# A change to a kernel

A Trainium2 kernel in raw Bass. Each change is traced through the code before it is run; then its result is given, and at the end why.

## The inputs

From the reference program:

~~~python
D_MODEL = 1024
BATCH = 1
SEQ = 1024
DEPTH = 2
N_HEADS = D_MODEL // 128
QK_NOPE_DIM = 64
QK_ROPE_DIM = 32
QK_HEAD_DIM = QK_NOPE_DIM + QK_ROPE_DIM
V_HEAD_DIM = 64
ATTN_WIDTH = N_HEADS * V_HEAD_DIM
Q_LORA_RANK = D_MODEL // 4
KV_LORA_RANK = D_MODEL // 4
ROPE_THETA = 10000.0
Q_BLOCK = 128
FOURIER_WIDTH = D_MODEL // 2
FOURIER_GROUP_DIM = 128
N_FOURIER_GROUPS = FOURIER_WIDTH // FOURIER_GROUP_DIM
N_BRANCHES = 2
NORM_EPS = 1e-6
IN_WIDTH = (Q_LORA_RANK + KV_LORA_RANK + QK_ROPE_DIM + ATTN_WIDTH
            + 2 * FOURIER_WIDTH + N_BRANCHES * D_MODEL)
DEPTH_2 = 1
D_MIX = D_MODEL
ATT_HEADS = 8
ATT_HEAD_DIM = 64
ATT_WIDTH = ATT_HEADS * ATT_HEAD_DIM
KV_LATENT = 128
IDX_HEADS = 8
IDX_DIM = 32
TOPK_MAX = 256
SSM_WIDTH = D_MIX - ATT_WIDTH
GROUP_CH = 16
N_GROUPS = SSM_WIDTH // GROUP_CH
STATE = 64
DT_MIN = 0.001
DT_MAX = 0.1
LN_EPS = 1e-5
RMS_EPS = 1e-6
DEEPNORM_ALPHA = (2 * DEPTH_2) ** 0.25
DEEPNORM_BETA = (8 * DEPTH_2) ** -0.25
def setup_inputs(seed=0):
    out = dict(first_inputs(seed))
    for name, value in second_inputs(seed + 1).items():
        if name != "x":
            out[name + "_2"] = value
    return out
def setup_inputs(seed=0):
    import zlib
    import numpy as np
    out = dict(_drawn_inputs(seed))
    spreads = {}
    factors = {'norm_g': 4.479,
     'q_latent_g': 8.0,
     'kv_latent_g': 8.0,
     'w_uq': 3.597,
     'w_ukv': 3.25,
     'q_head_g': 8.0,
     'k_head_g': 8.0,
     'w_attn_proj': 3.245,
     'b_merge': 8.0,
     'kv_norm_g_2': 8.0,
     'w_uk_2': 3.288,
     'w_uv_2': 2.678,
     'log_dt_2': 64.0,
     'a_re_2': 64.0,
     'a_im_2': 64.0,
     'b_re_2': 64.0,
     'b_im_2': 64.0,
     'c_re_2': 64.0,
     'c_im_2': 64.0,
     'b_glu_2': 64.0,
     'ln_b_2': 5.699}
    for name, (base, spread) in spreads.items():
        noise = np.random.default_rng([zlib.crc32(name.encode()), seed]).standard_normal(out[name].shape)
        drawn = base * np.exp(spread * noise) if base else spread * noise
        out[name] = __import__('jax').numpy.asarray(drawn.astype(out[name].dtype))
    for name, factor in factors.items():
        out[name] = (out[name] * factor).astype(out[name].dtype)
    return out
~~~

## The kernel

This version passes the check below. Parts that the changes do not touch are left out, as marked.

~~~python
from contextlib import ExitStack
import numpy as np
import concourse.bass as bass
from concourse import mybir
ALU = mybir.AluOpType
ACT = mybir.ActivationFunctionType
AX = mybir.AxisListType
F32 = mybir.dt.float32
F32R = mybir.dt.float32r
P = 128
S = 1024
D = 1024
NT = S // P
KD = D // P
L = 2
H = 8
QL = KVL = 256
NOPE, ROPE, VD = 64, 32, 64
# ... lines 19 to 29 left out
UNITS = H * NT
# ... lines 31 to 35 left out
W_SLOTS = 2
# ... lines 37 to 40 left out
IH, ID = 8, 32
TOPK = 256
CH, NG, NST = 16, 32, 64
# ... lines 44 to 46 left out
NPAIR = NG // 2
HP = NPAIR // 4
ALPHA = 2 ** 0.25
LN_EPS = 1e-5
MASKED = -3.0e38
TAKEN = -3.4e38
C2_C, C2_GA, C2_U, C2_GS = 512, 936, 1448, 1960
NIDX = C2_GA - C2_C
S5_LOADS = 4 + 2
LATE = [(3, 7)] + [(t, h) for t in (4, 5, 6) for h in (1, 3, 5, 6, 7)]
START = [("x", 0)] + [s for t in range(NT - 1) for s in (("x", t + 1), ("c", t))] + [("c", NT - 1)]
def start_banks(i):
    return (1 + 2 * i) % 8, (2 + 2 * i) % 8
def qk_steps(h):
    return [1, 2, 3, 5] if h == 1 else [NT * (h - 1) + n for n in (-1, 1, 3, 5)]
QK_TURNS = {u: (h, i) for h in range(1, H) for i, u in enumerate(qk_steps(h))}
class Banks:
    def __init__(self, full, free):
        self.full, self.free = full, free
        self.n = [1] * 8
    def count(self, b):
        return self.n[b]
    def take(self, b):
        self.n[b] += 1
        return self.n[b] - 1
# ... lines 72 to 74 left out
class Steps:
    def __init__(self, eng, sem):
        self.eng, self.sem, self.n = eng, sem, 0
# ... lines 78 to 82 left out
    def link(self, ins):
        self.done(ins)
        self.wait()
def build(nc, a, out):
    with ExitStack() as ctx:
        def sb(name, shape, dt=F32):
            return ctx.enter_context(nc.sbuf_tensor(name, shape, dt))
# ... lines 90 to 93 left out
        def sem(name):
            return ctx.enter_context(nc.semaphore(name))
        PS = ctx.enter_context(nc.psum_tensor("PS", [P, 8, 512], F32))
        hT, hHi = sb2("hT", "hHi", [P, KD, S])
        R0, uHi = sb2("R0", "uHi", [P, 8, 1024])
# ... lines 99 to 104 left out
        ident = sb("ident", [P, P])
# ... lines 106 to 125 left out
        rsum, rinv = sums[:, 0:UNITS], sums[:, UNITS:2 * UNITS]
# ... lines 127 to 138 left out
        r0 = R0[:, :, :].rearrange("p a b -> p (a b)")
# ... lines 140 to 167 left out
        r3a, r3b, r2b, hTf = flat(R3a), flat(R3b), flat(R2b), flat(hT)
        xT = hT
        sel, at = [], 0
        for t in range(NT):
            w = (t + 1) * P
            half, lo = (r2a, at) if t < 7 else (r2b, 0)
            sel.append(half[:, lo:lo + w])
            at += w
        c2 = r2b[:, 1024:2048].rearrange("p (t c) -> p t c", t=NT)
        c2T = r2b[:, 2048:3072]
# ... lines 178 to 185 left out
        UT = r0[:, 4096:8192].rearrange("p (g c) -> p g c", g=NG)
        yT = r0[:, 4096:8192].rearrange("p (k s) -> p k s", k=4)
# ... lines 188 to 193 left out
        CT = flat(u_mid).rearrange("p (i q c) -> p i q c", i=2, q=NPAIR)
        Bb = rt[:, :, :, :].rearrange("p a b c -> p (a b c)").rearrange("p (i q c) -> p i q c", i=2, q=NPAIR)
# ... lines 196 to 204 left out
        K16 = [part(r3a, 0, f)[0:CH].rearrange("p (g c) -> p g c", g=2 * HP) for f in range(2)]
        rot = [part(r3a, 0, f).rearrange("p (i q c) -> p i q c", i=2, q=HP) for f in range(2)]
        TT = [part(r3a, 2048, f).rearrange("p (g c) -> p g c", g=2 * HP) for f in range(2)]
# ... lines 208 to 211 left out
        DT = rinv[0:CH, 0:NG]
        dtmp = kro[0:CH, 0:2 * HP, 0:CH]
        vb = [r3b[:, 0:512], r3b[:, 512:1024]]
        gb = [r3b[:, 1024:1536], r3b[:, 1536:2048]]
# ... lines 216 to 233 stand in the diff
        w_in_slot = [sem(f"w_loaded{s}") for s in range(W_SLOTS)]
        w_used = [sem(f"w_used{s}") for s in range(W_SLOTS)]
        s_const = sem("constants_loaded")
        s_xin = [sem(f"x_loaded{t}") for t in range(NT)]
# ... lines 238 to 294 left out
        s2_glu = sem("glu_ready")
        s2_wk = sem("wuk_loaded")
        s2_wv = sem("wuv_loaded")
# ... lines 298 to 303 stand in the diff
        s2_od = [sem(f"out_tile_written{i}") for i in range(2)]
        s_dve = sem("dve_steps")
        s_act = sem("act_steps")
# ... lines 307 to 323 left out
        marks = {}
        block = ctx.enter_context(nc.Block())
        @block.tensor
        def _(pe):
# ... lines 328 to 330 left out
            def begin(b):
                pe.wait_ge(free[b], bk.take(b))
                return PS[:, b, :]
# ... lines 334 to 339 left out
            for l in range(L):
                pe.wait_ge(s_par, 96 * l + 96)
                b0 = begin(0)
                pe.transpose(b0[:, 0:P], rows[:, :], ident[:, :]).then_inc(full[0], 1)
# ... lines 344 to 365 left out
                for m in range(4):
                    pe.wait_ge(s_uwlo, l * 4 + m + 1)
                    for n in range(2):
# ... lines 369 to 371 left out
                        for k in range(KD):
# ... lines 373 to 375 left out
                            if m == n == k == 0:
                                mm.then_inc(w_used[0], 1)
# ... lines 378 to 382 left out
                for t in range(NT):
                    pe.wait_ge(s_cn, l * NT + t + 1)
                    o = begin(t % 8)
                    for k in range(4):
                        mm = pe.transpose(o[:, k * P:(k + 1) * P], c_tok[:, t, k * P:(k + 1) * P], ident[:, :])
                        if t == k == 0:
                            mm.then_inc(w_used[1], 1)
# ... lines 390 to 408 left out
                for j in range(NT):
                    o = begin(j % 8)
                    e, s0 = j // 4, (j % 4) * P
                    for g in range(FG):
# ... lines 413 to 415 left out
                        if j == g == 0:
                            mm.then_inc(w_used[0], 1)
# ... lines 418 to 442 left out
                def qk_turn(h, i):
                    pe.wait_ge(s_stage, l * 2 * H + 2 * h + i // 2 + 1)
                    o = begin(7)
                    for j in range(4):
                        t = 4 * (i % 2) + j
                        mm = pe.transpose(o[0:QK, j * P:(j + 1) * P], stage[:, i // 2, t, :], ident[:, :])
                        if h == i == j == 0:
                            mm.then_inc(w_used[1], 1)
# ... lines 451 to 502 left out
                pe.transpose(o[:, 0:P], sums[:, :], ident[:, :]).then_inc(full[0], 1)
# ... lines 504 to 548 left out
                for i in range(2 * KD):
# ... lines 550 to 553 left out
                    for t in range(NT):
# ... lines 555 to 557 left out
                        if t == k == 0:
                            mm.then_inc(w_used[(13 + n) % W_SLOTS], 1)
# ... lines 560 to 566 left out
                pe.nop().then_inc(w_used[1], 1)
# ... lines 568 to 587 left out
            pe.transpose(o[:, P:P + KD], rows[0:KD, :], ident[0:KD, 0:KD]).then_inc(full[0], 1)
# ... lines 589 to 618 left out
            def gates(i, last, tiles=range(4)):
                wz = k_of(weights2(i))
                for m in tiles:
                    for n in range(2):
                        b = 2 * m + n
                        o = begin(b)
                        for k in range(KD):
                            mm = pe.matmul(o, wz[:, k, m * P:(m + 1) * P], xT[:, k, n * 512:(n + 1) * 512],
                                           start=(k == 0), stop=(k == 7))
                            if m == n == k == 0 and last is not None:
                                mm.then_inc(w_used[last], 1)
                        mm.then_inc(full[b], 1)
            m1_free = {}
            def s5_kernel(f):
# ... lines 633 to 643 left out
                for k in range(HP):
                    qq = f * HP + k
                    for lo, hi in ((0, CH), (CH, P)):
                        for j, (ct, ca) in enumerate(((CT[:, 0, qq, :], ca_re[p]), (CT[:, 1, qq, :], ca_ni[p]))):
                            for i in range(2):
                                r_ = slice(NST * i, NST * i + NST)
# ... lines 650 to 667 left out
            def s5_outputs(f):
# ... lines 669 to 677 left out
                for k in range(HP):
                    for j, ca in enumerate((ca_re[p], ca_ni[p])):
                        for i in range(2):
                            r_ = slice(NST * i, NST * i + NST)
# ... lines 682 to 688 left out
            for v in range((NT - 2) * IH):
# ... lines 690 to 693 left out
                for n in range((w + 511) // 512):
# ... lines 695 to 697 left out
                    if n == 0 and w > 512 and v == 2 * IH:
                        mm.then_inc(w_used[0], 1)
# ... lines 700 to 719 left out
            for b in range(8):
                o = begin(b)
                for k in range(4):
                    g = 4 * b + k
                    mm = pe.transpose(o[:, k * P:(k + 1) * P], r0[:, g * P:(g + 1) * P], ident[:, :])
                    if b == k == 0:
                        mm.then_inc(w_used[1], 1)
# ... lines 727 to 743 left out
            for i in range(CL):
                o = begin(i)
                for k in range(4):
                    mm = pe.transpose(o[:, k * P:(k + 1) * P], Y[:, i, k * P:(k + 1) * P], ident[:, :])
                    if i == k == 0:
                        mm.then_inc(w_used[1], 1)
# ... lines 750 to 752 left out
            for m in range(4):
                for n in range(2):
                    for br in range(2):
                        b = (4 * m + 2 * n + br) % 8
                        o = begin(b)
                        for k in range(4):
                            mm = pe.matmul(o, wg[:, k, (4 * br + m) * P:(4 * br + m + 1) * P],
                                           yT[:, k, n * 512:(n + 1) * 512], start=(k == 0), stop=(k == 3))
# ... lines 761 to 796 stand in the diff
                pe.wait_ge(free[2 * (u % 2)], bk.count(2 * (u % 2)))
                for j in range(2):
                    if 4 * j > t:
                        continue
                    o = begin(4 + j)
                    for c in range(4 * j, min(4 * j + 4, t + 1)):
# ... lines 803 to 865 stand in the diff
            sp.dma_start(dft_d[:, :], a["c_dft_d"]).then_inc(s_const, 16)
            sp.dma_start(cosT[:, :, :], a["c_cos"].rearrange("(t p) c -> p t c", p=P)).then_inc(s_const, 16)
            sp.dma_start(sinT[:, :, :], a["c_sin"].rearrange("(t p) c -> p t c", p=P)).then_inc(s_const, 16)
            def parameters(l):
                for dst, name, n in [(0, "norm_g", KD), (KD, "q_latent_g", 2), (KD + 2, "kv_latent_g", 2)]:
                    sp.dma_start(rows[dst:dst + n, :], a[name][l].rearrange("(k p) -> k p", p=P)).then_inc(s_par, 16)
                sp.dma_start(rows[KD + 4:N_ROWS, :],
                             a["b_merge"][l].rearrange("b (k p) -> (b k) p", p=P)).then_inc(s_par, 16)
                sp.dma_start(gq[:, :], a["q_head_g"][l].partition_broadcast(P)).then_inc(s_par, 16)
                sp.dma_start(gk[:, :], a["k_head_g"][l].partition_broadcast(P)).then_inc(s_par, 16)
            def chunk(l, i):
# ... lines 877 to 881 left out
                sp.wait_ge(w_used[s], takes)
                slot = W[:, s, 0:4096]
                k512 = slot.rearrange("p (k c) -> p k c", k=8)
                def load(dst, src):
                    sp.dma_start(dst, src).then_inc(w_in_slot[s], 16)
# ... lines 887 to 917 left out
            sp.wait_ge(s_init, 3)
            parameters(0)
            for l in range(L):
                chunk(l, 0)
                chunk(l, 1)
                for t in range(NT):
                    sp.wait_ge(s_xin[t], 16)
                sp.wait_ge(s_xnew, l + 1)
                sp.dma_start(xres.rearrange("(t p) d -> p t d", p=P), x1[:, :, :]).then_inc(s_xsave, 16)
                for i in range(2, 5):
                    chunk(l, i)
                sp.wait_ge(s_o, l + 1)
                chunk(l, 5)
                sp.wait_ge(s_rsT, l + 1)
                sp.dma_start(rsums.rearrange("h (t p) -> (h t) p", p=P), rsT).then_inc(s_rsw, 16)
                sp.wait_ge(s_rsw, 16 * l + 16)
                for h in range(H):
                    r_ = slice(VD * (h % 2), VD * (h % 2) + VD)
                    sp.dma_start(sums_bc[r_, h // 2, :], rsums[h].partition_broadcast(VD)).then_inc(s_bc, 16)
# ... lines 937 to 940 left out
                sp.wait_ge(s_xsave, l * 16 + 16)
                sp.dma_start(x1[:, :, :], xres.rearrange("(t p) d -> p t d", p=P)).then_inc(s_xback, 16)
            sp.wait_ge(s_xnew, L + 1)
            def small(dst, src, q):
                sp.dma_start(dst, src).then_inc(q, 16)
            def load2(i, srcs):
                sl = i % W_SLOTS
                sp.wait_ge(w_used[sl], 1 + L * W_TAKES[sl] + i // W_SLOTS)
                for dst, src in srcs(W[:, sl, 0:4096]):
                    sp.dma_start(dst, src).then_inc(w_in_slot[sl], 16)
# ... lines 951 to 969 left out
            for i, n in enumerate(["c_re_2", "c_im_2"]):
                for hh in range(2):
                    small(craw[:, 4 * i:4 * i + 4, hh * NST:(hh + 1) * NST],
                          a[n][0].rearrange("g c p -> (g c) p").rearrange("(k r) p -> r k p", r=P), s2_par)
            for i, n in enumerate(["b_re_2", "b_im_2"]):
                small(Braw[:, i], a[n][0].rearrange("(q h) p c -> (h p) q c", h=2), s2_par)
            load2(1, cols(C2_U, SW))
            small(xres.rearrange("(t p) d -> p t d", p=P), x1[:, :, :], s_xsave)
            load2(2, cols(C2_GA, AW))
            for f in range(4):
                if f == 2:
                    load2(3, cols(C2_GS, SW))
                if f >= 2:
                    sp.wait_ge(full[7], marks["y", f - 2])
                sp.wait_ge(s2_K, f + 1)
                for j in range(CL):
                    sp.dma_start(TT[f % 2][j * CH:(j + 1) * CH, :, j * CH:P], K16[f % 2][:, :, 0:(CL - j) * CH]
                                 ).then_inc(s2_TT[f % 2], 16)
            load2(4, lambda slot: [(slot.rearrange("p (k c) -> p k c", k=4),
                                    a["w_glu_2"][0].rearrange("(k p) c -> p k c", p=P))])
# ... lines 990 to 1010 stand in the diff
                sp.wait_ge(s2_od[i], 16 * (NT // 2))
        @block.scalar
        def _(act):
# ... lines 1014 to 1018 left out
            def arrive(b):
                act.wait_ge(full[b], bk.take(b) + 1)
                return PS[:, b, :]
            for l in range(L):
                def x_std(t):
                    act.wait_ge(s_xin[t], 16)
                    act.wait_ge(free[t], x_done[t])
                    st.link(act.activation(xn[t], x1[:, t, :], ACT.Square, accum_out=ssx[:, t:t + 1]))
                    act.activation(ssx[:, t:t + 1], ssx[:, t:t + 1], ACT.Sqrt, bias=eps[:, :], scale=1.0 / D
                                   ).then_inc(s_std, 1)
                def rounded_for_u(k):
                    act.activation(uHi[:, k, :], hT[:, k, :], ACT.Copy).then_inc(s_uhi, 1)
                def u_weights(m):
                    if m >= 2:
                        act.wait_ge(s_uwdone, l * 3 + m - 1)
                    act.activation(uwHi[m % 2], w_tile(act, l, 1, m), ACT.Copy).then_inc(s_uwhi, 1)
# ... lines 1035 to 1037 left out
                bk.take(0)
                for i, (what, t) in enumerate(START):
# ... lines 1040 to 1048 left out
                    for j in range(2):
# ... lines 1050 to 1053 left out
                        if j == 0:
                            act.activation(kpe[:, t, :], o[:, QL:QL + ROPE], ACT.Copy).then_inc(free[b[0]], 1)
                    st.wait()
                    act.activation(ssc[:, 2 * t:2 * t + 2], ssc[:, 2 * t:2 * t + 2], ACT.Sqrt, bias=eps[:, :],
                                   scale=1.0 / QL).then_inc(free[b[1]], 1)
# ... lines 1059 to 1065 left out
                for b in range(8):
# ... lines 1067 to 1069 left out
                    act.activation(uT[:, b // 2, (b % 2) * 512:(b % 2 + 1) * 512], o, ACT.Copy).then_inc(free[b], 1)
# ... lines 1071 to 1086 left out
                for j in range(NT):
                    o = arrive(j)
                    act.activation(V[:, j, :], o, ACT.Copy).then_inc(free[j], 1)
# ... lines 1090 to 1093 left out
                act.activation(v_mid, o[0:1, :], ACT.Copy).then_inc(free[0], 1)
                for g in range(FG):
                    bk.take(g)
                    o = arrive(4 + g)
                    act.activation(odd[:, g, :], o, ACT.Copy).then_inc(free[4 + g], 1)
                o = arrive(0)
                act.activation(fT[:, :, S // 2:HF], o[:, 0:FG].unsqueeze(2), ACT.Copy).then_inc(free[0], 1)
# ... lines 1101 to 1105 left out
                def round_h(k):
                    act.activation(hTmp[k], hT[:, k, :], ACT.Copy).then_inc(s_hhi, 1)
                def in_place(k):
                    act.wait_ge(s_hlo, l * KD + k + 1)
                    act.activation(hHi[:, k, :], hT[:, k, :], ACT.Copy).then_inc(s_hin[0], 1)
                for i in range(4):
                    qk_copy(0, i)
                for u in range(UNITS + 1):
                    if u >= 1:
                        bk.take(4)
                        if u % 2 == 0:
                            o = arrive(5)
                            act.activation(PT[1][:, 512:1024], o, ACT.Copy).then_inc(free[5], 1)
                        else:
                            bk.take(5)
                    if u < UNITS:
# ... lines 1122 to 1124 left out
                        act.activation(Pb[u % 2], PS[:, b:b + 2, :].rearrange("p a c -> p (a c)"), ACT.Exp,
                                       bias=negm[:, u:u + 1], accum_out=rsum[:, u:u + 1]).then_inc(free[b], 1)
# ... lines 1127 to 1135 left out
                def round_weights(c):
# ... lines 1137 to 1139 left out
                    act.activation(wHi[c % 2], w, ACT.Copy).then_inc(s_whi, 1)
# ... lines 1141 to 1150 left out
                act.activation(rsT, o[UNITS:P, 0:P], ACT.Copy).then_inc(free[0], 1)
# ... lines 1152 to 1177 left out
                for i in range(2 * KD):
                    n, k = i // KD, i % KD
                    if n == 0:
                        act.wait_ge(s_mT, l * 16 + 2 * k + 2)
                        act.activation(mTmp[k % 2], mT[:, k, :], ACT.Copy).then_inc(s_mhi, 1)
# ... lines 1183 to 1185 left out
                    act.activation(woHi[i % 4], w, ACT.Copy).then_inc(s_ohi, 1)
                    if n == 0:
                        act.wait_ge(s_mlo, l * KD + k + 1)
                        act.activation(mHi[:, k, :], mT[:, k, :], ACT.Copy).then_inc(s_min, 1)
# ... lines 1190 to 1199 left out
            for i in range(6):
                o = arrive(i)
                m, n = i // 2, i % 2
                if m < 2:
                    act.activation(qiT[:, m, n * 512:(n + 1) * 512], o, ACT.Copy).then_inc(free[i], 1)
                    continue
                act.wait_ge(s2_kz, 1)
                for j in range(4):
                    r_ = slice(ID * j, ID * (j + 1))
# ... lines 1209 to 1218 left out
            for i, b in enumerate((7, 0)):
                o = arrive(b).rearrange("p (q h c) -> p q h c", q=NPAIR, h=2)
                act.activation(CT[0:NST, i], o[0:NST, :, 0, :], ACT.Copy, scale=1.0 - 2 * i)
                act.activation(CT[NST:P, i], o[NST:P, :, 1, :], ACT.Copy, scale=1.0 - 2 * i).then_inc(free[b], 1)
# ... lines 1223 to 1234 left out
            def s5_kernel(f):
                p = f % 2
                for i in range(2):
                    o = arrive(i)
                    act.activation(M1[p][:, i], o.rearrange("p (q c) -> p q c", q=HP), ACT.Copy).then_inc(free[i], 1)
# ... lines 1240 to 1259 left out
            for j in range(2):
                o = arrive(j)
                act.activation(c2T[:, j * 512:(j + 1) * 512], o, ACT.Copy).then_inc(free[j], 1)
            for j in range(CL):
                o = arrive(j)
                act.activation(U4[:, :, j, :], o.rearrange("p (g c) -> p g c", g=NG), ACT.Copy).then_inc(free[j], 1)
# ... lines 1266 to 1284 left out
            for i in range(CL):
                o = arrive(i)
                act.activation(yT[:, :, i:S:CL], o.rearrange("p (k c) -> p k c", k=4), ACT.Copy).then_inc(free[i], 1)
# ... lines 1288 to 1294 left out
                    act.activation(vb[i % 2], o, ACT.Identity, bias=pT[:, m:m + 1]).then_inc(free[b], 1)
                    o = arrive(b + 1)
                    act.activation(gb[i % 2], o, ACT.Sigmoid, bias=pT[:, 4 + m:5 + m]).then_inc(free[b + 1], 1)
# ... lines 1298 to 1355 stand in the diff
        def _(dve):
            bk = Banks(full, free)
            st = Steps(dve, s_dve)
            for q in (*full, *free, *w_used, s_xnew):
# ... lines 1360 to 1365 left out
            def arrive(b):
                dve.wait_ge(full[b], bk.take(b) + 1)
                return PS[:, b, :]
            for l in range(L):
# ... lines 1370 to 1374 left out
                def norm(t):
                    dve.wait_ge(s_std, l * NT + t + 1)
                    st.link(dve.reciprocal(rsx[:, t:t + 1], ssx[:, t:t + 1]))
# ... lines 1378 to 1465 left out
                dve.reciprocal(rsh[:, :, :, :], rsh[:, :, :, :]).then_inc(s_hrs, 1)
# ... lines 1467 to 1475 left out
                def head_out(h):
# ... lines 1477 to 1481 left out
                    dve.tensor_copy(dst[:, 1], o[VD:P, :].rearrange("p (a c) -> p a c", c=P)).then_inc(free[6], 1)
# ... lines 1483 to 1495 left out
                for u in range(UNITS + 1):
# ... lines 1497 to 1505 left out
                    if u >= 1:
                        if u % 2 == 1:
                            arrive(5)
                            bk.take(4)
                            dve.tensor_copy(PT[0][:, 0:512], PS[:, 4, :]).then_inc(free[4], 1)
                            dve.tensor_copy(PT[0][:, 512:1024], PS[:, 5, :]).then_inc(free[5], 1)
# ... lines 1512 to 1731 left out
            dve.tensor_tensor(Bb[:, 1], Bb[:, 1], Braw[:, 1], ALU.add).then_inc(s2_prep, 1)
# ... lines 1733 to 1764 left out
            def select(t, part=range(TOPK // 8)):
                for _ in part:
                    st.link(dve.max(m8, sel[t]))
                    st.link(dve.match_replace(sel[t], m8, sel[t], TAKEN))
# ... lines 1769 to 1771 left out
            def scan(f):
                p = f % 2
                dve.wait_ge(s2_w, f + 1)
                for i in range(2):
                    for q in range(HP):
# ... lines 1777 to 1779 left out
                        z = dve.tensor_tensor_scan(st_[p][:, i, q, :], s5c[:, 0, qq:qq + 1].broadcast_to([P, NC]),
# ... lines 1781 to 1791 left out
            scan(2)
            scan(3)
            select(5, range(16, TOPK // 8))
# ... lines 1795 to 1826 stand in the diff
            half_free = {}
            def layer_norm(t):
                x = xt[t % 2]
                dve.wait_ge(s2_sq, t + 1)
                st.link(dve.reciprocal(rsx[:, t:t + 1], rsx[:, t:t + 1]))
# ... lines 1832 to 1844 stand in the diff
                b = 2 * (u % 2)
                arrive(b)
                w = (t + 1) * P
# ... lines 1848 to 1855 stand in the diff
                    turned(u - 1)
# ... lines 1857 to 1886 stand in the diff
            bk = Banks(full, free)
            st = Steps(pool, s_pool)
            q3 = q_tok.rearrange("p t (h c) -> p t h c", h=H)
            pool.wait_ge(s_const, 64)
            for l in range(L):
# ... lines 1892 to 1896 left out
                def over(gain, n):
                    return gain.unsqueeze(1).broadcast_to([P, NT, n])
                for h in range(H):
# ... lines 1900 to 1903 left out
                    st.link(pool.tensor_tensor(qs, q3[:, :, h, :], rq.broadcast_to([P, NT, QK]), ALU.mult))
                    st.link(pool.tensor_tensor(qs, qs, over(gq[:, :], QK), ALU.mult))
# ... lines 1906 to 1908 left out
                    st.link(pool.tensor_tensor(rtp[:, 3], x1p, sinT[:, :, :], ALU.mult))
                    st.link(pool.tensor_tensor(x1p, rtp[:, 0], rtp[:, 1], ALU.subtract))
# ... lines 1911 to 1913 left out
                    st.link(pool.tensor_tensor(ks[:, :, 0:NOPE], k_tok[:, :, h, :],
                                               rk.broadcast_to([P, NT, NOPE]), ALU.mult))
# ... lines 1916 to 1937 left out
            def prep(f):
                p = f % 2
                if f == 0:
                    pool.wait_ge(free[7], marks["C"][0])
                    pool.wait_ge(free[0], marks["C"][1])
                if f >= 2:
                    pool.wait_ge(full[7], marks["y", f - 2])
# ... lines 1945 to 1973 left out
            def skip(f):
# ... lines 1975 to 1977 left out
                pool.wait_ge(free[3], marks["kernel", f])
# ... lines 1979 to 2020 left out
            def rotate(f):
# ... lines 2022 to 2024 left out
                pool.wait_ge(free[5], marks["states", f])
# ... lines 2026 to 2105 left out
~~~

## The check

Each version is built for the chip and then run in the instruction-level simulator with its race detector on. The run must end, and the outputs must be finite and agree with the reference within bounds. A version can fail by a data race, a semaphore race, a deadlock, NaN or inf, wrong values, a read of memory that it has not written, or a refusal by the build. The simulator fills memory that was never written with NaN and refuses most reads of bytes that still belong to an earlier tile.

## Change 1, to the kernel above

~~~diff
--- before.py
+++ after.py
@@ -53,7 +53,7 @@
 C2_C, C2_GA, C2_U, C2_GS = 512, 936, 1448, 1960
 NIDX = C2_GA - C2_C
 S5_LOADS = 4 + 2
-LATE = [(3, 7)] + [(t, h) for t in (4, 5, 6) for h in (1, 3, 5, 6, 7)]
+LATE = [(3, 7)] + [(t, h) for t in (4, 5, 6) for h in (1, 2, 5, 6, 7)]
 START = [("x", 0)] + [s for t in range(NT - 1) for s in (("x", t + 1), ("c", t))] + [("c", NT - 1)]
 def start_banks(i):
     return (1 + 2 * i) % 8, (2 + 2 * i) % 8
@@ -216,18 +216,19 @@
         kvg = sinT[:, :, :].rearrange("p a b -> p (a b)")
         qT2 = R3a
         wuk = r3b[:, 2048:2560]
-        wukT = CT.rearrange("p i q c -> p (i q c)").rearrange("p (m c) -> p m c", m=4)
-        wuv = Bb.rearrange("p i q c -> p (i q c)").rearrange("p (h d) -> p h d", h=H)
-        qlT = R0
+        wuv = Bb.rearrange("p i q c -> p (i q c)")
+        kT2 = r0[:, 0:4096].rearrange("p (m s) -> p m s", m=4)
+        v2 = r0[:, 4096:8192].rearrange("p (t c) -> p t c", t=NT)
         Pb2 = [r3b[:, 0:1024], r3b[:, 1024:2048]]
         xt = [r3b[:, 2048:3072], r3b[:, 3072:4096]]
-        lng, lnb = r3a[:, 0:1024], r3a[:, 1024:2048]
-        att = [r3a[:, 2048:2560], r3a[:, 2560:3072]]
-        olT = [r3a[:, 3072:3584], r3a[:, 3584:4096]]
-        PT2 = [hTf[:, i * 4096:(i + 1) * 4096].rearrange("p (k c) -> p k c", k=NT) for i in range(2)]
+        PT2 = [hTf[:, i * 1024:(i + 1) * 1024] for i in range(4)]
+        lng, lnb = hTf[:, 4096:5120], hTf[:, 5120:6144]
+        att = hTf[:, 6144:6656].rearrange("p (m c) -> p m c", m=4)
+        rbc = [hTf[:, 7168 + 512 * i:7680 + 512 * i].rearrange("p (m c) -> p m c", m=4) for i in range(2)]
         tri = dft_d[:, 0:P]
         ki4 = r3b[:, 2304:2304 + KD * 4 * ID].rearrange("p (k c) -> p k c", k=KD)
         xres = nc.dram_tensor("xres", (S, D), F32, kind="Internal").ap()
+        rsums2 = nc.dram_tensor("rsums2", (NT, 2, H // 2, P), F32, kind="Internal").ap()
         rsums = nc.dram_tensor("rsums", (H, S), F32, kind="Internal").ap()
         full = [sem(f"bank_full{b}") for b in range(8)]
         free = [sem(f"bank_free{b}") for b in range(8)]
@@ -298,6 +299,10 @@
         s2_ln = sem("ln_parameters_loaded")
         s2_nm = sem("masked_scores_ready")
         s2_xt = [sem(f"x_tile_loaded{i}") for i in range(2)]
+        s2_ri = sem("second_sums_inverted")
+        s2_rw = sem("second_sums_written")
+        s2_bc = sem("second_sums_spread")
+        s2_gate = sem("attention_gated")
         s2_r = sem("centred_ready")
         s2_sq = sem("ln_std_ready")
         s2_o = sem("out_tile_ready")
@@ -761,36 +766,30 @@
                         mm.then_inc(full[b], 1)
                     marks["glu", 2 * m + n] = (b, bk.count(b))
             gates(5, 0)
-            qT_free = [bk.count(b) for b in range(8)]
             pe.wait_ge(s2_wk, 16)
-            o = begin(0)
             for m in range(4):
-                mm = pe.transpose(o[:, m * P:(m + 1) * P], wuk[:, m * P:(m + 1) * P], ident[:, :])
-                if m == 0:
-                    mm.then_inc(w_used[1], 1)
-            mm.then_inc(full[0], 1)
-            for b in range(8):
-                pe.wait_ge(free[b], qT_free[b] + (b == 0))
-            for h in range(H):
                 for n in range(2):
-                    b = (1 + 2 * h + n) % 8
+                    b = 2 * m + n
                     o = begin(b)
-                    r_ = slice(VD * (h % 2), VD * (h % 2) + VD)
-                    pe.matmul(o, wukT[r_, h // 2, :], qT2[r_, h // 2, n * 512:(n + 1) * 512],
+                    pe.matmul(o, wuk[:, m * P:(m + 1) * P], c2T[:, n * 512:(n + 1) * 512],
                               start=True, stop=True).then_inc(full[b], 1)
-            marks["qlat"] = bk.count(0)
+            pe.nop().then_inc(w_used[1], 1)
+            pe.wait_ge(s2_wv, 16)
+            for t in range(NT):
+                o = begin(t)
+                pe.matmul(o, c2T[:, t * P:(t + 1) * P], wuv, start=True, stop=True).then_inc(full[t], 1)
             marks["attention"] = list(bk.n)
             for b in range(8):
                 pe.wait_ge(free[b], bk.count(b))
-            pe.wait_ge(s2_wv, 16)
             def scores2(u):
                 t, h = u // H, u % H
                 b = 2 * (u % 2)
                 begin(b)
                 w = (t + 1) * P
+                r_ = slice(VD * (h % 2), VD * (h % 2) + VD)
                 for n in range((w + 511) // 512):
-                    mm = pe.matmul(PS[:, b + n, 0:min(512, w - 512 * n)], qlT[:, h, t * P:(t + 1) * P],
-                                   c2T[:, n * 512:min(w, n * 512 + 512)], start=True, stop=True)
+                    mm = pe.matmul(PS[:, b + n, 0:min(512, w - 512 * n)], qT2[r_, h // 2, t * P:(t + 1) * P],
+                                   kT2[r_, h // 2, n * 512:min(w, n * 512 + 512)], start=True, stop=True)
                 mm.then_inc(full[b], 1)
             def p_turn2(u):
                 t = u // H
@@ -803,63 +802,50 @@
                         mm = pe.transpose(o[:, (c % 4) * P:(c % 4 + 1) * P], Pb2[u % 2][:, c * P:(c + 1) * P], ident[:, :])
                     mm.then_inc(full[4 + j], 1)
                 pt2[u] = (bk.count(4), bk.count(5))
-            def latent_out(t, hg):
-                u = H * t + 4 * hg + 3
-                pe.wait_ge(free[4], pt2[u][0])
-                pe.wait_ge(free[5], pt2[u][1])
-                o = begin(6)
+            def pv_pair2(p):
+                t, m = p // 4, p % 4
+                pe.wait_ge(free[4], pt2[2 * p + 1][0])
+                pe.wait_ge(free[5], pt2[2 * p + 1][1])
+                if m == 0:
+                    begin(6)
                 for k in range(t + 1):
-                    mm = pe.matmul(o, c2[:, k, :], PT2[hg][:, k, :], start=(k == 0), stop=(k == t))
-                mm.then_inc(full[6], 1)
-                ol_free[hg] = bk.count(6)
-            def att_out(t):
-                o = begin(7)
-                pe.wait_ge(free[6], ol_free[1])
-                for h in range(H):
-                    mm = pe.matmul(o[:, h * VD:(h + 1) * VD], olT[h // 4][:, (h % 4) * P:(h % 4 + 1) * P], wuv[:, h, :],
-                                   start=True, stop=True)
-                mm.then_inc(full[7], 1)
-            def att_turn(t):
-                pe.wait_ge(free[7], bk.count(7))
-                o = begin(6)
-                for k in range(4):
-                    mm = pe.transpose(o[:, k * P:(k + 1) * P], att[t % 2][:, k * P:(k + 1) * P], ident[:, :])
-                mm.then_inc(full[6], 1)
-                turn_free[0] = bk.count(6)
-            def out_half(t, n, half):
+                    for e in range(2):
+                        h = 2 * m + e
+                        mm = pe.matmul(PS[VD * e:VD * e + VD, 6, m * P:(m + 1) * P], v2[:, k, h * VD:(h + 1) * VD],
+                                       PT2[(2 * p + e) % 4][:, k * P:(k + 1) * P], start=(k == 0), stop=(k == t))
+                if m == 3:
+                    mm.then_inc(full[6], 1)
+            def out_half(t, n, half, b=7):
                 if (n, half) == (1, 0):
-                    pe.wait_ge(free[6], turn_free[0])
+                    pe.wait_ge(s2_gate, t + 1)
                     if t == 0:
                         pe.wait_ge(s2_glu, 8)
                 wo = k_of(weights2(6 + n)) if t == half == 0 else k_of(W[:, n, :])
-                o = begin(6 + n) if half == 0 else PS[:, 6 + n, :]
+                o = begin(b) if half == 0 else PS[:, b, :]
                 for k in range(4 * half, 4 * half + 4):
                     mm = pe.matmul(o, mix[:, k, t * P:(t + 1) * P], wo[:, k, :], start=(k == 0), stop=(k == 7))
                 if half == 1:
-                    mm.then_inc(full[6 + n], 1)
-            pt2, ol_free, turn_free = {}, {}, {}
+                    mm.then_inc(full[b], 1)
+            pt2 = {}
             scores2(0)
             for u in range(H * NT):
                 t, h = u // H, u % H
                 if u + 1 < H * NT:
                     scores2(u + 1)
-                if h == 5:
-                    latent_out(t, 0)
-                if t >= 1:
-                    if h == 1:
-                        latent_out(t - 1, 1)
-                    if h == 2:
-                        att_out(t - 1)
-                    if h == 3:
-                        att_turn(t - 1)
-                    if h >= 4:
-                        out_half(t - 1, 1 - (h - 4) // 2, h % 2)
+                if u >= 2 and u % 2 == 0:
+                    pv_pair2(u // 2 - 1)
+                if h in (1, 3) and t >= 2:
+                    out_half(t - 2, 0, h // 2)
+                if h in (5, 7) and t >= 1:
+                    out_half(t - 1, 1, h // 2 - 2)
                 p_turn2(u)
-            latent_out(NT - 1, 1)
-            att_out(NT - 1)
-            att_turn(NT - 1)
-            for i in range(4):
-                out_half(NT - 1, 1 - i // 2, i % 2)
+            pv_pair2(4 * NT - 1)
+            for half in range(2):
+                out_half(NT - 2, 0, half)
+            for half in range(2):
+                out_half(NT - 1, 1, half, 4)
+            for half in range(2):
+                out_half(NT - 1, 0, half, 5)
         @block.sync
         def _(sp):
             sp.dma_start(ident[:, :], a["c_ident"]).then_inc(s_const, 16)
@@ -990,21 +976,32 @@
             load2(5, cols(0, AW))
             sp.wait_ge(full[7], marks["y", 3])
             small(wuk.rearrange("p (h d) -> p h d", h=H), a["w_uk_2"][0].rearrange("h c d -> c h d"), s2_wk)
-            small(wuv, a["w_uv_2"][0].rearrange("h c d -> c h d"), s2_wv)
+            small(wuv.rearrange("p (h d) -> p h d", h=H), a["w_uv_2"][0].rearrange("h c d -> c h d"), s2_wv)
             for n in range(2):
                 load2(6 + n, lambda slot, n=n: [(slot.rearrange("p (k c) -> p k c", k=KD),
                       a["w_out_2"][0, :, n * 512:(n + 1) * 512].rearrange("(k p) c -> p k c", p=P))])
-            sp.wait_ge(full[0], marks["qlat"])
+            for b in range(8):
+                sp.wait_ge(full[b], marks["attention"][b])
             small(lng, a["ln_g_2"][0].partition_broadcast(P), s2_ln)
             small(lnb, a["ln_b_2"][0].partition_broadcast(P), s2_ln)
             sp.wait_ge(s_xsave, 16 * (L + 1))
+            for t in range(2):
+                small(xt[t], xres[t * P:(t + 1) * P, :], s2_xt[t])
             for t in range(NT):
-                if t >= 2:
-                    sp.wait_ge(s2_od[t % 2], 16 * (t // 2))
-                small(xt[t % 2], xres[t * P:(t + 1) * P, :], s2_xt[t % 2])
+                sp.wait_ge(s2_ri, t + 1)
+                for e in range(2):
+                    sp.dma_start(rsums2[t, e].rearrange("m q -> q m"), rinv[:, H * t + e:H * t + H:2],
+                                 allow_slow_non_contiguous=True).then_inc(s2_rw, 16)
+                sp.wait_ge(s2_rw, 32 * (t + 1))
+                for e in range(2):
+                    small(rbc[t % 2][VD * e:VD * e + VD].rearrange("p m c -> p (m c)"),
+                          rsums2[t, e].rearrange("m q -> (m q)").partition_broadcast(VD), s2_bc)
                 if t >= 1:
                     sp.wait_ge(s2_o, t)
                     small(out[0, (t - 1) * P:t * P, :], xt[(t - 1) % 2], s2_od[(t - 1) % 2])
+                    if t + 1 < NT:
+                        sp.wait_ge(s2_od[(t + 1) % 2], 16 * ((t + 1) // 2))
+                        small(xt[(t + 1) % 2], xres[(t + 1) * P:(t + 2) * P, :], s2_xt[(t + 1) % 2])
             sp.wait_ge(s2_o, NT)
             small(out[0, (NT - 1) * P:, :], xt[(NT - 1) % 2], s2_od[(NT - 1) % 2])
             for i in range(2):
@@ -1298,58 +1295,38 @@
             for b in range(8):
                 o = arrive(b)
                 act.activation(qT2[:, b // 2, (b % 2) * 512:(b % 2 + 1) * 512], o, ACT.Copy).then_inc(free[b], 1)
-            o = arrive(0)
-            act.activation(wukT[:, :, :], o.rearrange("p (m c) -> p m c", m=4), ACT.Copy).then_inc(free[0], 1)
-            for h in range(H):
-                for n in range(2):
-                    b = (1 + 2 * h + n) % 8
-                    o = arrive(b)
-                    act.activation(qlT[:, h, n * 512:(n + 1) * 512], o, ACT.Copy, scale=64.0 ** -0.5
-                                   ).then_inc(free[b], 1)
-            def latent_copy(hg):
-                o = arrive(6)
-                act.activation(olT[hg], o, ACT.Copy).then_inc(free[6], 1)
+            for b in range(8):
+                o = arrive(b)
+                act.activation(kT2[:, b // 2, (b % 2) * 512:(b % 2 + 1) * 512], o, ACT.Copy, scale=64.0 ** -0.5
+                               ).then_inc(free[b], 1)
+            for t in range(0, NT, 2):
+                o = arrive(t)
+                act.activation(v2[:, t, :], o, ACT.Copy).then_inc(free[t], 1)
             def ln_std(t):
                 act.wait_ge(s2_r, t + 1)
                 st.link(act.activation(r2b[:, 3072:4096], xt[t % 2], ACT.Square, accum_out=rsx[:, t:t + 1]))
                 act.activation(rsx[:, t:t + 1], rsx[:, t:t + 1], ACT.Sqrt, bias=epsl[:, :], scale=1.0 / D
                                ).then_inc(s2_sq, 1)
+            bk.n = list(marks["attention"])
+            def turned_high(u):
+                t = u // H
+                if t < 4:
+                    return
+                o = arrive(5)
+                w = (t - 3) * P
+                act.activation(PT2[u % 4][:, 512:512 + w], o[:, 0:w], ACT.Copy).then_inc(free[5], 1)
             for u in range(H * NT):
                 t, h = u // H, u % H
-                if u >= 1:
-                    tp = (u - 1) // H
-                    hp = (u - 1) % H
-                    bk.take(4)
-                    if tp >= 4:
-                        o = arrive(5)
-                        n = tp - 3
-                        act.activation(PT2[hp // 4][:, 4:4 + n, (hp % 4) * P:(hp % 4 + 1) * P],
-                                       o[:, 0:n * P].rearrange("p (k c) -> p k c", k=n), ACT.Copy).then_inc(free[5], 1)
                 b = 2 * (u % 2)
-                bk.take(b)
                 act.wait_ge(s2_nm, u + 1)
                 w = (t + 1) * P
                 act.activation(Pb2[u % 2][:, 0:w], Pb2[u % 2][:, 0:w], ACT.Exp, scale=-1.0,
                                bias=negm[:, u:u + 1], accum_out=rsum[:, u:u + 1]).then_inc(free[b], 1)
-                if h == 5:
-                    latent_copy(0)
-                if t >= 1 and h == 1:
-                    latent_copy(1)
-                if t >= 1 and h == 2:
-                    bk.take(7)
-                if t >= 1 and h == 3:
-                    bk.take(6)
-                if t >= 1 and h == 5:
-                    bk.take(7)
-                if t >= 1 and h == 7:
-                    bk.take(6)
-                if t >= 2 and h == 2:
+                if u >= 1:
+                    turned_high(u - 1)
+                if t >= 2 and h == 6:
                     ln_std(t - 2)
-            bk.take(4)
-            o = arrive(5)
-            act.activation(PT2[1][:, 4:8, 3 * P:4 * P], o.rearrange("p (k c) -> p k c", k=4), ACT.Copy
-                           ).then_inc(free[5], 1)
-            latent_copy(1)
+            turned_high(H * NT - 1)
             ln_std(NT - 2)
             ln_std(NT - 1)
         @block.vector
@@ -1795,32 +1772,34 @@
             select(6)
             select(7, range(0, TOPK // 8 - len(LATE)))
             bk.n = list(marks["attention"])
+            for t in range(1, NT, 2):
+                dve.wait_ge(full[t], bk.n[t])
+                dve.tensor_copy(v2[:, t, :], PS[:, t, :]).then_inc(free[t], 1)
             dve.wait_ge(s2_glu, 8)
             dve.wait_ge(s2_ln, 32)
-            def att_norm(t):
+            def sums_inverted(t):
                 dve.wait_ge(free[2], sums2[t])
-                st.link(dve.reciprocal(rinv[:, H * t:H * t + H], rsum[:, H * t:H * t + H]))
-                o = arrive(7)
-                dve.tensor_tensor(att[t % 2].rearrange("p (h d) -> p h d", h=H), o.rearrange("p (h d) -> p h d", h=H),
-                                  rinv[:, H * t:H * t + H].unsqueeze(2).broadcast_to([P, H, VD]), ALU.mult
-                                  ).then_inc(free[7], 1)
+                dve.reciprocal(rinv[:, H * t:H * t + H], rsum[:, H * t:H * t + H]).then_inc(s2_ri, 1)
             def att_gate(t):
                 o = arrive(6)
+                dve.wait_ge(s2_bc, 32 * (t + 1))
+                dve.tensor_tensor(att, o.rearrange("p (m c) -> p m c", m=4), rbc[t % 2], ALU.mult).then_inc(free[6], 1)
+                dve.wait_ge(free[6], bk.count(6))
                 m = mix[:, 0:4, t * P:(t + 1) * P]
-                dve.tensor_tensor(m, m, o.rearrange("p (k c) -> p k c", k=4), ALU.mult).then_inc(free[6], 1)
-            def residual(t, n):
+                dve.tensor_tensor(m, m, att, ALU.mult).then_inc(s2_gate, 1)
+            def residual(t, n, b=7):
                 x = xt[t % 2]
                 if n == 1:
                     dve.wait_ge(s2_xt[t % 2], 16 * (t // 2 + 1))
-                o = arrive(6 + n)
+                o = arrive(b)
                 xx = x[:, n * 512:(n + 1) * 512]
                 dve.scalar_tensor_tensor(out=xx, in0=xx, scalar=ALPHA, in1=o, op0=ALU.mult, op1=ALU.add
-                                         ).then_inc(free[6 + n], 1)
+                                         ).then_inc(free[b], 1)
                 if n == 1:
-                    half_free[t] = bk.count(7)
+                    half_free[t] = (b, bk.count(b))
                     return
-                dve.wait_ge(free[7], half_free[t])
-                dve.wait_ge(free[6], bk.count(6))
+                dve.wait_ge(free[half_free[t][0]], half_free[t][1])
+                dve.wait_ge(free[b], bk.count(b))
                 st.link(dve.tensor_reduce(ssc[:, NT + t:NT + t + 1], x, AX.X, ALU.add))
                 ts(ssc[:, NT + t:NT + t + 1], ssc[:, NT + t:NT + t + 1], -1.0 / D, None, ALU.mult)
                 dve.tensor_scalar(x, x, ssc[:, NT + t:NT + t + 1], None, ALU.add).then_inc(s2_r, 1)
@@ -1832,13 +1811,12 @@
                 stt(x, x, rsx[:, t:t + 1], lng, ALU.mult, ALU.mult)
                 dve.tensor_tensor(x, x, lnb, ALU.add).then_inc(s2_o, 1)
             def turned(u):
-                t, h = u // H, u % H
-                n = min(4, t + 1)
+                t = u // H
+                w = min(4, t + 1) * P
                 o = arrive(4)
                 if t >= 4:
                     bk.take(5)
-                dve.tensor_copy(PT2[h // 4][:, 0:n, (h % 4) * P:(h % 4 + 1) * P],
-                                o[:, 0:n * P].rearrange("p (k c) -> p k c", k=n)).then_inc(free[4], 1)
+                dve.tensor_copy(PT2[u % 4][:, 0:w], o[:, 0:w]).then_inc(free[4], 1)
             sums2 = {}
             for u in range(H * NT):
                 t, h = u // H, u % H
@@ -1848,8 +1826,8 @@
                 if h == H - 1:
                     sums2[t] = bk.count(b)
                 if u >= 2:
-                    bp = 2 * (u % 2)
-                    dve.wait_ge(full[4 + (((u - 2) // H) >= 4)], bk.count(4 + (((u - 2) // H) >= 4)))
+                    bp = 4 + ((u - 2) // H >= 4)
+                    dve.wait_ge(full[bp], bk.count(bp))
                 dve.tensor_tensor_reduce(Pb2[u % 2][:, 0:w], PS[:, b:b + 2, :].rearrange("p a c -> p (a c)")[:, 0:w],
                                          sel[t], -1.0, 3.4e38, ALU.add, ALU.min, negm[:, u:u + 1]).then_inc(s2_nm, 1)
                 if u >= 1:
@@ -1857,30 +1835,26 @@
                 if (t, h) in LATE:
                     i = TOPK // 8 - len(LATE) + LATE.index((t, h))
                     select(7, range(i, i + 1))
-                if h == 5:
-                    bk.take(6)
                 if t >= 2:
                     if h == 0:
+                        residual(t - 2, 1)
+                    if h == 4:
                         residual(t - 2, 0)
-                    if h == 4:
+                    if h == 7:
                         layer_norm(t - 2)
                 if t >= 1:
                     if h == 1:
-                        bk.take(6)
-                    if h == 2:
-                        att_norm(t - 1)
+                        sums_inverted(t - 1)
                     if h == 3:
                         att_gate(t - 1)
-                    if h == 6:
-                        residual(t - 1, 1)
             turned(H * NT - 1)
+            sums_inverted(NT - 1)
+            residual(NT - 2, 1)
             residual(NT - 2, 0)
-            bk.take(6)
-            att_norm(NT - 1)
             att_gate(NT - 1)
             layer_norm(NT - 2)
-            residual(NT - 1, 1)
-            residual(NT - 1, 0)
+            residual(NT - 1, 1, 4)
+            residual(NT - 1, 0, 5)
             layer_norm(NT - 1)
         @block.gpsimd
         def _(pool):
~~~

### Trace

1. Hunks in order.
 - `LATE`: head 3 becomes head 2 for tiles 4 to 6.
 - Views: `wuv` flat, `kT2` and `v2` over r0, four `PT2` slots, `lng`, `lnb`, `att` and `rbc` over hTf, and DRAM `rsums2`.
 - Semaphores: `s2_ri`, `s2_rw`, `s2_bc`, `s2_gate`.
 - Tensor: per-head keys and values replace the latent form, plus `pv_pair2`, `out_half` with a bank argument, and a new tail.
 - Sync: loads wait on `marks["attention"]`, inverse sums go through DRAM, and the `xt` schedule moves.
 - Scalar: copies of `kT2` and even `v2`, and `turned_high`.
 - Vector: odd `v2`, `sums_inverted`, `att_gate`, `residual` with a bank, and reordered calls.

2. `LATE` has 1 + 3*5 = 16 entries before and after. `select(7, range(0, 32-16))` leaves rounds 16 to 31, the last at (6,7), before the reduce at u=56 reads `sel[7]`. The count is unchanged.

3. hTf holds 8192 columns: `PT2` 0..4095, `lng`/`lnb` 4096..6143, `att` 6144..6655, `rbc` 7168..8191. Nothing overlaps. `xT` is the same memory, last read by `gates(5, 0)`. The DMAs into it follow `sp.wait_ge(full[b], marks["attention"][b])` for all eight banks, which the value matmuls satisfy after the gates. Matmuls complete in program order. `PT2` writes follow full[4] or full[5], later still.

4. `v2` covers `yT`. Can it be written while the GLU matmuls read it? Each copy waits for its own value matmul, which is behind every GLU matmul on the tensor queue. `kT2` lies in r0 0..4095, which the removed `qlT` also covered; some other readers of it are not printed, and the first write still follows the gates.

5. Values: `wuk` is c by (h d), so `matmul(o, wuk[:, m], c2T)` gives keys with row 64*(h%2)+d in block h//2. `qT2[r_, h//2]` matches. The scale 64^-0.5 moved to `kT2`. `matmul(o, c2T[:, tile], wuv)` gives tokens by (h d), matching `v2[:, k, h*VD:...]`.

6. `pe.nop().then_inc(w_used[1], 1)` frees slot 1, which `gates(5)` reads. A nop is not a completion signal, as the Trainium skill's PSUM page says. Can it fire early? Before it, `begin(7)` in the key loop waits on free[7] from the scalar copy of the last `qT2` block, and that copy waited on full[7] of the last gate matmul. The slot's readers have ended. The key matmuls in flight read `wuk` in r3b, which `xt` overwrites only after the attention marks.

7. Banks before attention: scalar takes 0..7 for keys, then 0,2,4,6; vector sets `bk.n` to the marks and takes 1,3,5,7 by `dve.wait_ge(full[t], bk.n[t])`. The tensor queue waits on all eight free counts before `scores2(0)`. Scalar then also sets `bk.n`, which covers its untaken odd banks.

8. `scores2`: K=64, with row tile 0 for even heads into banks 0/1 and row tile 64 for odd heads into banks 2/3. Unordered writes from different row tiles of one tiling mode into one bank × quadrant would collide; here u and u+2 share parity, so each bank pair sees one row tile only.

9. `pv_pair2`: e=0 writes partitions 0..63 and e=1 writes 64..127 of bank 6. Does interleaving their starts spoil sums? `first_mm` clears one bank in the quadrants written, and the two halves own different quadrants. Within a half, m=0 has finished all k before m=1 starts; clearing bits leaves its data. `begin(6)` runs at m=0 and full[6] rises at m=3: once per tile, as `att_gate` takes it.

10. `PT2` reuse: slot u%4 is written after `p_turn2(u)`. The pair holding u-4 is issued at iteration u-2 or earlier, ahead of that transpose. For u=34, pair (30,31) runs at iteration 32. Reads wait on `pt2[2p+1]`; for t<4 the bank 5 count is the one already reached. `Pb2[u%2]` waits on full[4] or full[5] of u-2, whose count vector took in `turned(u-2)` at iteration u-1.

11. Hang through u? Tensor iteration u needs `turned(u-1)` and `turned_high(u-1)`. Both sit after reduce(u) and exp(u), which need `scores2(u)`, issued at u-1. No cycle appears.

12. Bank 7 for tile 0: tensor n=1 at (1,5),(1,7), n=0 at (2,1),(2,3); vector `residual(0,1)` at (2,0), `residual(0,0)` at (2,4). Tile 1's n=1 begins at (2,5), after that release. Middle tile 3 repeats this at (4,5) to (5,4). `out_half(0,1,0)` waits `s2_gate` 1, from `att_gate(0)` at (1,3); that needs pair 3, issued at (1,0).

13. Inverse sums: `sums_inverted(0)` at (1,1) waits free[2] at `sums2[0]`, exp of u=7. Sync writes 2 DMAs, waits `s2_rw` 32, then spreads 2, and vector waits `s2_bc` 32. Could tile 1's increments satisfy tile 0's wait? They need `s2_ri` 2, from (2,1), after `att_gate(0)` at (1,3). That ordering also protects `rbc`. At the end `att_gate(6)` at (7,3) precedes `sums_inverted(7)`. The broadcast puts head 2m+e on partitions 64e..64e+63, as bank 6 has it. The source is [128,4] and the destination view [128,4]; `allow_slow_non_contiguous=True` is an argument whose definition is not shown.

14. Sync loop: iteration t waits `s2_o` t, from `layer_norm(t-1)` at (t+1,7), before iteration t+1 serves `s2_ri` t+2 from (t+2,1). At t=1 it reloads `xt[0]` with tile 2 after `s2_od[0]` 16. At t=6 it waits `s2_od[1]` 48 for tiles 1, 3, 5. `residual(t+1,1)` at (t+3,0) comes later. Iteration 7 issues the broadcast before waiting `s2_o` 7, so the tail does not block.

15. Layer norm: `residual(t-2,0)` at h=4, `ln_std(t-2)` at h=6, `layer_norm(t-2)` at h=7. The order fits.

16. Tail: tensor does pair 31, `out_half(6,0)`, then tile 7 in banks 4 and 5. Vector does `turned(63)`, inversion, both residuals of tile 6, `att_gate(7)`, `layer_norm(6)`, and the residuals in 4 and 5. Bank 5 is taken by vector for t≥4, so counts agree. Scalar's `turned_high(63)` frees bank 5 before `begin(5)`.

17. Same-engine hazards: `att` is read after `dve.wait_ge(free[6], bk.count(6))`. `residual` n=0 waits both recorded counts before the reduction. The gated product signals itself with `s2_gate`.

18. No fault has followed. The riskiest new access is the gate's read of `rbc`, closed by `dve.wait_ge(s2_bc, 32 * (t + 1))` with the next spread held behind `s2_ri`. What remains is the unseen builder argument and unprinted users of r0. The forecast is a pass.

Verdict before the run: it passes the check (chance of passing: 83 in 100).

### Result

The version deadlocked.

~~~text
DeadlockException: Deadlock detected!
simulate(): machine quiescent with 35 timeline(s) still parked — deadlock:
  core 0 I-10387: parked on SemWait { wait: SyncWait { sync_type: semaphore, id: 114, ant_name: Some("bank_free6"), wait_mode: sem_ge_imm, wait_value: Some(95), wait_reg: None }, receive_overhead_ns: 29 }
  core 0 I-11713: parked on SemWait { wait: SyncWait { sync_type: semaphore, id: 195, ant_name: Some("second_sums_inverted"), wait_mode: sem_ge_imm, wait_value: Some(2), wait_reg: None }, receive_overhead_ns: 0 }
  core 0 I-13961: parked on SemWait { wait: SyncWait { sync_type: semaphore, id: 192, ant_name: Some("masked_scores_ready"), wait_mode: sem_ge_imm, wait_value: Some(13), wait_reg: None }, receive_overhead_ns: 8 }
[cut]
~~~

## Trying a fix

The parked waits are `bank_free6` at 95, sync's `s2_ri` at 2 and scalar's `s2_nm` at 13, so `reduce` 12 never ran. Step 11 omits `begin(6)` inside `pv_pair2`. At u=10 the tensor queue issues `scores2(11)`, then `pv_pair2(4)`, the first pair of tile 1; its `begin(6)` waits for tile 0's release of bank 6. Only `att_gate(0)` gives that, and the change calls it at `h == 3`, u=11, behind `turned(10)`. `turned(10)` waits for `p_turn2(10)`, which stands behind the blocked pair: a cycle. Each later tile repeats it. With the tensor order and the bank kept, the repair must release bank 6 with no dependence on `p_turn2` of iteration (t,2). Gating at `h == 2` follows only `turned` of (t,1); it keeps the tensor order and the inversion at `h == 1`.

~~~diff
--- before.py
+++ after.py
@@ -1846,5 +1846,5 @@
                     if h == 1:
                         sums_inverted(t - 1)
-                    if h == 3:
+                    if h == 2:
                         att_gate(t - 1)
             turned(H * NT - 1)
~~~

At u=10 vector needs `p_turn2(9)`, pair 3 from u=8 and the spread started at u=9, all issued before `pv_pair2(4)` blocks, so bank 6 is released. The gate still precedes the next `sums_inverted`, which keeps `rbc`, `s2_bc` and `s2_ri` ordered, and each count is unchanged. Bank 7 and the tail show no like cycle. The remaining risk is a race or wrong values beyond tile 0, which the deadlock hid, and unprinted users of shared memory. Chance of passing: 85 in 100.

The patched version passed the check.

The run confirms that the hang is gone and no second fault shows; the version was not run on a chip. The patch cures the cycle, with no part of the change undone. It gives up one iteration for the `rsums2` trip to overlap. The forecast's "all issued before" is false of the spread: sync issues it independently of `pv_pair2(4)`. Another place, untested, is `p_turn2(u)` ahead of `pv_pair2`.

## Why change 1 failed

The rule comes from the code: each queue's wait blocks what is behind it, so the release of a bank may need nothing issued behind the `begin` that waits for it. Before the change, the next `begin(6)` after `att_gate` at h=3 stood in `latent_out(t, 0)` at h=5, behind `p_turn2` of h=3 and h=4. These are real semaphore waits, so a chip would hang too (not run).

The trace in hindsight. Step 11 went wrong. It asked about a hang, followed only scores, reduce, exp and the turned copies, and wrote "No cycle appears." It never placed `pv_pair2` between `scores2(u+1)` and `p_turn2(u)`. Step 9 recorded "`begin(6)` runs at m=0" but checked only how often it runs. Step 12 set `att_gate(0)` at (1,3) and checked what the gate needs, not who waits for the bank it frees.

Running u=10 by hand, one queue at a time, would have shown it; the lines needed stand in the listing (`begin`, `arrive`) and the diff. In the old form vector released bank 6 through `att_gate` at h=3 and `residual` at h=0, and scalar released it through `latent_copy`. What is new is a `begin(6)` at h=2, ahead of the `p_turn2` that vector must pass before a gate at h=3.

The 16 late rounds of step 2 and the `s2_od[1]` wait at 48 of step 14 hold on recount. Step 18's "No fault has followed" fell with step 11. The patched version leaves the rest of the schedule as the steps describe it.

To carry over. When a change moves the release of a PSUM bank, or the next `begin` on that bank, to another engine or loop slot, find the iteration of that `begin`. Check that the releasing call needs nothing issued behind that `begin` on the tensor queue, directly or through the calls ahead of it on its own queue.
